# A change to a kernel

A Trainium2 kernel in Tile for eight cores. Each change is traced through the code before it is run; then its result is given, and at the end why.

## The inputs

From the reference program:

~~~python
D_MODEL = 1024
BATCH = 1
SEQ = 512
DEPTH = 1
DEC_BATCH = 1
DEC_SEQ = 256
PAST_LEN = 128
GRID_W = 64
EPS = 1e-6
POOL_WIDTH = D_MODEL // 2
POOL_WINDOWS = (2, 4, 8, 16)
POOL_GROUPS = len(POOL_WINDOWS)
POOL_GROUP_DIM = POOL_WIDTH // POOL_GROUPS
HEAD_DIM = 64
N_Q_HEADS = 8
N_KV_HEADS = 2
GQA_GROUP = N_Q_HEADS // N_KV_HEADS
ATTN_WIDTH = N_Q_HEADS * HEAD_DIM
KV_WIDTH = N_KV_HEADS * HEAD_DIM
MIX_WIDTH = POOL_WIDTH + ATTN_WIDTH
IN_WIDTH = POOL_WIDTH + ATTN_WIDTH + 2 * KV_WIDTH
ROPE_HALF = HEAD_DIM // 2
ROPE_THETA = 10000.0
ATTN_SCALE = 1.0 / math.sqrt(HEAD_DIM)
Q_BLOCK = 128
PEER_HEADS = 8
PEER_NKEYS = 128
PEER_EXPERTS = PEER_NKEYS * PEER_NKEYS
PEER_KEY_DIM = 256
PEER_HALF = PEER_KEY_DIM // 2
PEER_TOPK = 16
PEER_CHUNK = 128
kernel_name = "hymba_pool_gqa_peer_encoder"
_drawn_inputs = setup_float32
def setup_float32(seed: int = 0) -> dict:
    key = jax.random.key(0)
    ks = jax.random.split(key, 15)
    f32 = jnp.float32
    nrm = lambda k, shape, s: jax.random.normal(k, shape, f32) * s
    return {
        "x_prompt": nrm(ks[0], (BATCH, SEQ, D_MODEL), 1.0),
        "x_sample": nrm(ks[1], (DEC_BATCH, DEC_SEQ, D_MODEL), 1.0),
        "norm1_g": 1.0 + nrm(ks[2], (DEPTH, D_MODEL), 0.02),
        "w_in": nrm(ks[3], (DEPTH, D_MODEL, IN_WIDTH), D_MODEL ** -0.5),
        "pool_w": nrm(ks[4], (DEPTH, POOL_GROUPS, POOL_GROUP_DIM, POOL_GROUP_DIM), POOL_GROUP_DIM ** -0.5),
        "pool_scale": 1.0 + nrm(ks[5], (DEPTH, POOL_WIDTH), 0.02),
        "q_norm_g": 1.0 + nrm(ks[6], (DEPTH, HEAD_DIM), 0.02),
        "k_norm_g": 1.0 + nrm(ks[7], (DEPTH, HEAD_DIM), 0.02),
        "w_out": nrm(ks[8], (DEPTH, MIX_WIDTH, D_MODEL), MIX_WIDTH ** -0.5),
        "norm2_g": 1.0 + nrm(ks[9], (DEPTH, D_MODEL), 0.02),
        "peer_wq": nrm(ks[10], (DEPTH, D_MODEL, PEER_HEADS * PEER_KEY_DIM), D_MODEL ** -0.5),
        "peer_subkeys": nrm(ks[11], (DEPTH, PEER_HEADS, 2, PEER_NKEYS, PEER_HALF), PEER_HALF ** -0.5),
        "peer_u": nrm(ks[12], (DEPTH, PEER_EXPERTS, D_MODEL), D_MODEL ** -0.5),
        "peer_v": nrm(ks[13], (DEPTH, PEER_EXPERTS, D_MODEL), PEER_HEADS ** -0.5),
    }
def setup_float32(seed=0):
    import zlib
    import numpy as np
    out = dict(_drawn_inputs(seed))
    spreads = {}
    factors = {'norm1_g': 2.779, 'pool_scale': 8.216, 'q_norm_g': 8.0, 'k_norm_g': 8.0, 'norm2_g': 21.362}
    for name, (base, spread) in spreads.items():
        noise = np.random.default_rng([zlib.crc32(name.encode()), seed]).standard_normal(out[name].shape)
        drawn = base * np.exp(spread * noise) if base else spread * noise
        out[name] = __import__('jax').numpy.asarray(drawn.astype(out[name].dtype))
    for name, factor in factors.items():
        out[name] = (out[name] * factor).astype(out[name].dtype)
    return out
def setup_inputs():
    return {k: jnp.asarray(v).astype(jnp.bfloat16) for k, v in setup_float32(0).items()}
~~~

## The kernel

This version passes the check below. Parts that the changes do not touch are left out, as marked.

~~~python
import numpy as np
from concourse import mybir, bass
F32 = mybir.dt.float32
F16 = mybir.dt.float16
BF16 = mybir.dt.bfloat16
I32 = mybir.dt.int32
ALU = mybir.AluOpType
ACTF = mybir.ActivationFunctionType
AX = mybir.AxisListType
GROUPS = [list(range(8))]
NC = 8
PP, SS = 64, 32
T = PP + SS
EPS = 1e-6
WINDOWS = (2, 4, 8, 16)
STAIR = ((0, 1, 16), (1, 2, 8), (2, 4, 5), (4, 8, 3), (8, 16, 1))
NCAND = sum((a1 - a0) * n for a0, a1, n in STAIR)
def input_shard_spec():
    chip = ("core_a", "core_b", "hbm")
    return {
        "peer_wq": (None, None, chip),
        "peer_subkeys": (None, chip, None, None, None),
# ... lines 23 to 33 stand in the diff
        sin = np.concatenate([-np.sin(ar), np.sin(ar), -np.sin(ac), np.sin(ac)], 1)
        tab[c] = np.concatenate([cos, sin], 1)
    return tab
def band_tables():
    tab = np.zeros((NC, 128, 4, T), np.float32)
# ... lines 39 to 45 stand in the diff
                if start + own + i < n:
# ... lines 47 to 53 stand in the diff
                    tab[c, base_row + i, g, col0 + i] -= 1.0
    return tab.astype(np.float16)
def bc(ap, shape, axis):
    return ap.unsqueeze(axis).to_broadcast(shape)
def kernel(tc, ins, outs):
    nc = tc.nc
    v, s, g, pe, sp = nc.vector, nc.scalar, nc.gpsimd, nc.tensor, nc.sync
    rope_d = nc.inline_tensor(rope_tables(), name="rope_tab")
    band_d = nc.inline_tensor(band_tables(), name="band_tab")
    id16_d = nc.inline_tensor(np.eye(128, dtype=np.float16), name="id16_tab")
    xp, xs_in = ins["x_prompt"], ins["x_sample"]
# ... lines 65 to 67 left out
    with ExitStack() as es:
        cp = es.enter_context(tc.sbuf_pool(name="const", bufs=1))
        big = es.enter_context(tc.sbuf_pool(name="big", bufs=1))
        pa = es.enter_context(tc.psum_pool(name="psA", bufs=2))
        pb = es.enter_context(tc.psum_pool(name="psB", bufs=4))
        kvP_all = big.tile([128, 2, NC, PP], F16, name="kvP_all")
        kvS_all = big.tile([128, 2, NC, SS], F16, name="kvS_all")
        xnP_all = big.tile([128, NC, 8, PP], F16, name="xnP_all")
        xnS_all = big.tile([128, NC, 8, SS], F16, name="xnS_all")
        sel = big.tile([128, 3, T], F16, name="sel")
        G_all = [big.tile([128, NC, 256], F16, name=f"G_all{j}") for j in range(6)]
        rcv = [big.tile([128, NC, 128], F16, name=f"rcv{j}") for j in range(6)]
        xnP_f, xnS_f = (t[:].rearrange("p r k t -> p (r k t)").bitcast(BF16) for t in (xnP_all, xnS_all))
# ... lines 81 to 105 stand in the diff
        for i in range(4):
            sp.dma_start(out=wA[:, 2 * i:2 * i + 2, 512:1024], in_=wi_r[:, 2 * i:2 * i + 2, 512:1024])
        for i in range(2):
            sp.dma_start(out=wA[:, 4 * i:4 * i + 4, 0:512], in_=wi_r[:, 4 * i:4 * i + 4, 0:512])
        qkg = cp.tile([T, 2, 64], BF16, name="qkg")
        def load_g(i, nm, n):
            g.dma_start(out=grow[i][0:n, :], in_=ins[nm][0, :].rearrange("(k p) -> k p", p=128))
        load_g(0, "norm1_g", 8)
# ... lines 114 to 125 stand in the diff
        load_g(1, "norm2_g", 8)
        pw = cp.tile([128, 4, 128], BF16, name="pw")
        g.dma_start(out=pw[:], in_=pool_w[0].rearrange("g i o -> i g o"))
        u_r = u[0].rearrange("(a p) d -> p a d", p=128)
        uR = []
        for j in range(6):
            f = G_all[j][:].rearrange("p r f -> p (r f)").bitcast(BF16)
            uR += [f[:, 0:1024], f[:, 1024:2048]]
        uR += [rcv[j][:].rearrange("p r f -> p (r f)").bitcast(BF16) for j in range(4)]
        def load_u(eng, i):
            if i < 6:
                f = G_all[i][:].rearrange("p r f -> p (r f)").bitcast(BF16).rearrange("p (a d) -> p a d", a=2)
                eng.dma_start(out=f, in_=u_r[:, 2 * i:2 * i + 2, :])
            else:
                for a in (2 * i, 2 * i + 1):
                    eng.dma_start(out=uR[a], in_=u_r[:, a, :])
        wB = big.tile([128, 8, 1024], BF16, name="wB", tag="wB")
# ... lines 143 to 145 left out
        eps = cp.tile([128, 1], F32, name="eps")
        v.memset(eps[:], EPS)
        ln64 = cp.tile([128, 1], F32, name="ln64")
        v.memset(ln64[:], -4.1588830833596715)
        ones = cp.tile([128, 128], BF16, name="ones")
        v.memset(ones[:], 1.0)
        idb = cp.tile([128, 128], BF16, name="idb")
        idf = cp.tile([128, 128], F32, name="idf")
        iota8 = cp.tile([128, 128, 8], F16, name="iota8")
        iotai = cp.tile([128, 4, 128], I32, name="iotai")
        uT = [big.tile([128, 8, 128], BF16, name=f"uT{a}") for a in range(16)]
        skT = big.tile([128, 2, 128], BF16, name="skT")
        half = [0]
        def fill(eng, n=1):
            for _ in range(n):
                a, h = divmod(half[0], 2)
                if a == 16:
                    return
                pt = pb.tile([128, 4, 128], BF16, name="ptu", tag="b")
                for k in range(4):
# ... lines 166 to 171 stand in the diff
        kvT = [cp.tile([128, 2, n], F16, name=f"kvT{n}") for n in (PP, SS)]
        with tc.sbuf_pool(name="mixer", bufs=1) as mp:
            v.tensor_copy(idb[:], id16)
            def gain(i, n):
                pg = pb.tile([128, n], BF16, name="pg", tag="b")
                pe.transpose(pg[:], grow[i][0:n, :], idb[0:n, 0:n])
                gT = cp.tile([128, n], F32, name=f"gT{i}")
                v.tensor_copy(gT[:], pg[:])
                return gT[:]
            g1 = gain(0, 8)
            hT = []
            for i in (0, 1):
                xT = pb.tile([128, 4, T], F32, name="xT", tag="b")
                for k in range(4):
                    pe.matmul(xT[:, k, :], x[0:T, (4 * i + k) * 128:(4 * i + k + 1) * 128], id16[0:T, 0:T], start=True, stop=True)
                h = mp.tile([128, 4, 128], F16, name=f"hT{i}")
                v.tensor_tensor(h[:, :, 0:T], xT[:], bc(g1[:, 4 * i:4 * i + 4], [128, 4, T], 2), ALU.mult)
                hT.append(h)
            junk = mp.tile([128, 1024], BF16, name="junk")
            ss1 = mp.tile([T, 1], F32, name="ss1")
            s.activation(junk[0:T, :], x[0:T, :], ACTF.Square, accum_out=ss1[:])
            L1 = mp.tile([T, 1], F32, name="L1")
            s.activation(L1[:], ss1[:], ACTF.Ln, scale=1.0 / 1024, bias=eps[0:T, :])
            rsq = mp.tile([T, 1], F32, name="rsq")
            s.activation(rsq[:], L1[:], ACTF.Exp, scale=-1.0, bias=ln64[0:T, :])
            rs1 = mp.tile([T, 1], F32, name="rs1")
            s.activation(rs1[:], L1[:], ACTF.Exp, scale=-0.5)
            lrs = mp.tile([T, 1], F32, name="lrs")
            v.tensor_scalar(lrs[:], L1[:], -0.5, None, ALU.mult)
            tabs = [mp.tile([T, 2, 64], F32, name=f"tabs{i}") for i in (0, 1)]
            def make_tabs(i, sc):
                v.scalar_tensor_tensor(tabs[i][:, 0, :], rope[:, 0:64], sc, qkg[:, i, :], ALU.mult, ALU.mult)
                for b in (0, 1):
                    f = lambda ap, bb: ap.rearrange("p (c b f) -> p c b f", c=2, b=2)[:, :, bb, :]
                    v.scalar_tensor_tensor(f(tabs[i][:, 1, :], b), f(rope[:, 64:128], b), sc, f(qkg[:, i, :], 1 - b),
# ... lines 207 to 215 stand in the diff
                for b in (0, 1):
                    f = lambda ap, bb: ap.rearrange("p (h c b f) -> p h c b f", c=2, b=2, f=16)[:, :, :, bb, :]
                    sn = f(tabs[ti][:, 1, :], b).to_broadcast([T, nh, 2, 16])
                    v.tensor_tensor(f(t2[:].rearrange("p h d -> p (h d)"), b), f(z, 1 - b), sn, ALU.mult)
                if between:
                    between()
                v.tensor_tensor(t1[:], z.rearrange("p (h d) -> p h d", d=64),
                                bc(tabs[ti][:, 0, :], [T, nh, 64], 1), ALU.mult)
                v.tensor_tensor(t1[:], t1[:], t2[:], ALU.add)
                return t1
            def head_scale(ss, nh, nm):
                rr = mp.tile([T, nh], F32, name="rr" + nm)
                s.activation(rr[:], ss, ACTF.Ln, scale=rsq[:], bias=eps[0:T, :])
                s.activation(rr[:], rr[:], ACTF.Exp, scale=-0.5, bias=lrs[:])
                return rr
            kv16 = mp.tile([T, 2, 128], F16, name="kv16")
# ... lines 232 to 239 stand in the diff
            ptk = pb.tile([128, 2, T], F16, name="ptk", tag="b")
            for k in range(8):
                if k == 6:
                    for i in (0, 1):
                        pe.transpose(ptk[:, i, :], kv16[:, i, :], id16[0:T, 0:T])
# ... lines 245 to 254 stand in the diff
            wait_kv = [send(dst[:], kt[:], repeat="R p c t -> S p c R t") for dst, kt in zip((kvP_all, kvS_all), kvT)]
            load_u(sp, 0)
            for i in range(2):
                sp.dma_start(out=wB[:, 4 * i:4 * i + 4, :], in_=wo_r[:, 4 * i:4 * i + 4, :])
            sp.dma_start(out=wqt[:], in_=wq[0].rearrange("(k p) n -> p k n", p=128))
            sp.dma_start(out=skR[:], in_=sk[0, 0].rearrange("p k e -> k p e"))
            for i in (1, 2, 3, 4):
# ... lines 262 to 270 stand in the diff
            q16 = [mp.tile([T, 2, 2, 64], F16, name=f"q16{hh}") for hh in (0, 1)]
# ... lines 272 to 308 stand in the diff
                for kv in (0, 1):
                    r = slice(kv * 64, kv * 64 + 64)
                    ps = pa.tile([128, 512], F32, name="sp2", tag=f"a{kv}")
# ... lines 312 to 318 stand in the diff
            nm = [mp.tile([128, 1], F32, name=f"nm{i}") for i in range(6)]
            l = [mp.tile([128, 1], F32, name=f"l{i}") for i in range(6)]
            dg = [mp.tile([128, 128], F16, name=f"dg{i}") for i in range(6)]
            def smax(i):
                v.tensor_reduce(nm[i][:], S[i], AX.X, ALU.max, negate=True)
                s.activation(p[i][:], S[i], ACTF.Exp, bias=nm[i][:], accum_out=l[i][:])
            def diag(i):
                v.reciprocal(l[i][:], l[i][:])
                v.tensor_scalar(dg[i][:], id16, l[i][:], None, ALU.mult)
            pps = [None] * 6
            def transp(i):
                pps[i] = pb.tile([128, nblk[i], 128], F32, name="ptp", tag="b")
                for b in range(nblk[i]):
# ... lines 332 to 347 stand in the diff
                pe.matmul(ps[:], qTs[r].rearrange("p h t -> p (h t)"),
# ... lines 349 to 383 stand in the diff
                    pe.matmul(ops[:, 2 * kv + j].rearrange("p h t -> p (h t)"), V2[:, b, kv].rearrange("p r d -> p (r d)"),
                              PT[i][:, b, :], start=b == 0, stop=b == 3)
            mixA = mp.tile([128, 4, T], F16, name="mixA")
            for h in (0, 1):
                r = slice(h * 64, h * 64 + 64)
                (s.copy if h else v.tensor_copy)(mixA[r, :, 0:PP], ops[r, :, h, :])
            ops2 = pb.tile([128, 2, 2, 2, 32], F32, name="ops2", tag="b")
            for kv in (0, 1):
                for b in range(2):
                    pe.matmul(ops2[:, kv].rearrange("p a h t -> p (a h t)"), V2[:, 4 + b, kv].rearrange("p r d -> p (r d)"),
                              PT[4 + kv][:, b, :], start=b == 0, stop=b == 1)
            for h in (0, 1):
# ... lines 396 to 404 stand in the diff
            for dh in (0, 1):
                for db in range(4):
                    for k in range(4):
                        pe.matmul(x1T[dh][:, db, 0:T], wB[:, 4 + k, (4 * dh + db) * 128:(4 * dh + db + 1) * 128], mixA[:, k, :],
                                  start=False, stop=k == 3 and db == 3)
                s.activation(sqx[dh][:], x1T[dh][:, :, 0:T], ACTF.Square)
                v.tensor_tensor(xg[dh][:], x1T[dh][:, :, 0:T], bc(g2[:, 4 * dh:4 * dh + 4], [128, 4, T], 2), ALU.mult)
            for db in range(8):
                pe.matmul(ss2[:], ones[:], sqx[db // 4][:, db % 4, :], start=db == 0, stop=db == 7)
            rs2 = mp.tile([128, T], F32, name="rs2")
            s.activation(rs2[:], ss2[:], ACTF.Ln, scale=1.0 / 1024, bias=eps[:])
            s.activation(rs2[:], rs2[:], ACTF.Exp, scale=-0.5)
            for dst, t0, t1 in ((xnTS, PP, T), (xnTP, 0, PP)):
                for dh in (0, 1):
                    v.tensor_tensor(dst[:, 4 * dh:4 * dh + 4, :], xg[dh][:, :, t0:t1], bc(rs2[:, t0:t1], [128, 4, t1 - t0], 1), ALU.mult)
                if t0:
                    wait_S = send(xnS_all[:], xnTS[:], repeat="R p k t -> S p R k t")
                else:
                    wait_P = send(xnP_all[:], xnTP[:], repeat="R p k t -> S p R k t")
            for i in (0, 1):
                s.copy(x1s[:, :, 4 * i:4 * i + 4].rearrange("p t b -> p b t"), x1T[i][:, :, 0:T])
        v.memset(uR[10][0:1, 0:1], 0.0)
        for i in range(5, 8):
            load_u(sp, i)
        v_r = vv[0].rearrange("(a p) d -> p a d", p=128)
        vA = big.tile([128, 10, 1024], BF16, name="vA", tag="wA")
        for i in range(2):
            sp.dma_start(out=vA[:, 5 * i:5 * i + 5, :], in_=v_r[:, 5 * i:5 * i + 5, :])
        vB = big.tile([128, 6, 1024], BF16, name="vB", tag="wB")
        sp.dma_start(out=vB[:], in_=v_r[:, 10:16, :])
        def vblk(a):
            return vA[:, a, :] if a < 10 else vB[:, a - 10, :]
        for i in range(8):
            fill(s if i % 2 else v)
        pts = pb.tile([128, 2, 128], BF16, name="skp", tag="b")
        for i in range(2):
# ... lines 441 to 446 stand in the diff
        def head_q(dst, src, n):
            for hf in (0, 1):
                ps = pb.tile([128, n], F32, name="qps", tag="b")
                for k in range(8):
                    pe.matmul(ps[:], wqt[:, k, hf * 128:(hf + 1) * 128], src[:, :, k, :], start=k == 0, stop=k == 7)
                (v.tensor_copy if hf else s.copy)(dst[:, hf, :], ps[:])
        sE = rp.tile([128, 6, 2, 128], I32, name="sE")
        sv = rp.tile([128, 6, 2, 16], F32, name="sv")
        def top(tl, src):
            ps = pb.tile([128, 2, 2, 128], F32, name="sps", tag="b")
            for jj, t in enumerate(tl):
                for hf in (0, 1):
                    pe.matmul(ps[:, jj, hf, :], src[:, hf, (t % 4) * 128:(t % 4) * 128 + 128], skT[:, hf, :], start=True, stop=True)
            v.scalar_tensor_tensor(sE[:, tl[0]:tl[0] + 2].rearrange("p a c b -> p (a c b)"),
                                   ps[:].bitcast(I32).rearrange("p a c b -> p (a c b)"), -128,
                                   iotai[:].rearrange("p a b -> p (a b)"), ALU.bitwise_and, ALU.bitwise_or)
            rows = [(sE[:, t, hf, :].bitcast(F32), sv[:, t, hf, :]) for t in tl for hf in (0, 1)]
            tmp = [rp.tile([128, 128], F32, name="tmp", tag="tmp", bufs=4) for _ in rows]
# ... lines 465 to 468 left out
            for (row, o), t in zip(rows, tmp):
                v.max(out=o[:, 8:16], in_=t[:])
        wait_S()
        head_q(qT2[1], xnS_all, 256)
        fill(s, 2)
        top((4, 5), qT2[1])
        wait_P()
# ... lines 476 to 482 stand in the diff
            v.tensor_scalar(c1[:], svi[:, :, 0, :], 127, 7, ALU.bitwise_and, ALU.logical_shift_left)
            v.tensor_scalar(c2[:], svi[:, :, 1, :], 127, None, ALU.bitwise_and)
            mx = rp.tile([128, 6, 1], F32, name="mx")
            v.tensor_scalar(mx[:], sv[:, :, 0, 0:1], 1.0 / 64, None, ALU.add)
            d1 = rp.tile([128, 6, 16], F32, name="d1")
            d2 = rp.tile([128, 6, 16], F32, name="d2")
            v.tensor_tensor(d1[:], sv[:, :, 0, :], mx[:].to_broadcast([128, 6, 16]), ALU.subtract)
            v.tensor_tensor(d2[:], sv[:, :, 1, :], sv[:, :, 1, 0:1].to_broadcast([128, 6, 16]), ALU.subtract)
            cand = rp.tile([128, 6, NCAND], F32, name="cand")
            code = rp.tile([128, 6, NCAND], I32, name="code")
            off = 0
            for a0, a1, nb in STAIR:
                na = a1 - a0
                shp = [128, 6, na, nb]
                for dst, p1, p2, op in ((cand, d1, d2, ALU.add), (code, c1, c2, ALU.bitwise_or)):
                    v.tensor_tensor(dst[:, :, off:off + na * nb].rearrange("p h (a b) -> p h a b", a=na),
                                    p1[:, :, a0:a1].unsqueeze(3).to_broadcast(shp),
                                    p2[:, :, 0:nb].unsqueeze(2).to_broadcast(shp), op)
                off += na * nb
            v.scalar_tensor_tensor(cand[:].bitcast(I32).rearrange("p a b -> p (a b)"),
                                   cand[:].bitcast(I32).rearrange("p a b -> p (a b)"), -16384,
                                   code[:].rearrange("p a b -> p (a b)"), ALU.bitwise_and, ALU.bitwise_or)
            cv = rp.tile([128, 6, 16], F32, name="cv")
            rest = rp.tile([128, 6, NCAND], F32, name="rest")
            for h in range(6):
                v.max(out=cv[:, h, 0:8], in_=cand[:, h, :])
            for h in range(6):
                v.match_replace(out=rest[:, h, :], in_to_replace=cv[:, h, 0:8], in_values=cand[:, h, :], imm_value=-3.0e38)
            for h in range(6):
                v.max(out=cv[:, h, 8:16], in_=rest[:, h, :])
# ... lines 513 to 518 stand in the diff
            v.reciprocal(cw[:], cw[:])
            v.scalar_tensor_tensor(cw[:].rearrange("p a b -> p (a b)"), th[:].rearrange("p a b -> p (a b)"), 1.0,
                                   cw[:].rearrange("p a b -> p (a b)"), ALU.add, ALU.mult)
            ii = rp.tile([128, 2, 6, 16], I32, name="ii")
            v.tensor_scalar(ii[:, 0], cvi, 7, 127, ALU.logical_shift_right, ALU.bitwise_and)
            v.tensor_scalar(ii[:, 1], cvi, 127, None, ALU.bitwise_and)
            sel_t = rp.tile([128, 6, 3, 16], F16, name="sel_t")
            v.tensor_copy(sel_t[:, :, 0:2, :].rearrange("p h i k -> p i h k"), ii[:])
            zs = rp.tile([128, 6, 1], F32, name="zs")
# ... lines 528 to 533 stand in the diff
            selT = rp.tile([48, NC, T], F16, name="selT")
            v.tensor_copy(selT[:, :, 0:PP], pts[:, 0:4, :].rearrange("p a (b t) -> p (a b) t", b=2))
            v.tensor_copy(selT[:, :, PP:T], pts[:, 4:6, :].rearrange("p a (b t) -> p (a b) t", b=4))
            return send(sel[:], selT[:].rearrange("p s t -> p (s t)"), rearrange="R (i k) (S t) -> S (R k) i t", sizes={"i": 3})
        gp = es.enter_context(tc.sbuf_pool(name="gates", bufs=2))
        x1g = cp.tile([128, 6, 128], F32, name="x1g")
        waits = [None] * 6
        def gate_batches():
            for j in range(6):
                gs = big.tile([128, 128, 16], F16, name="gs", tag="uraw", bufs=3)
                for hf in (0, 1):
                    t0 = 16 * j + 8 * hf
                    oo = (rp, big)[hf].tile([128, 2, 128, 8], F16, name="oo", tag=("sE", "wqt")[hf])
                    o1, o2 = oo[:, 0], oo[:, 1]
                    shp = [128, 128, 8]
                    v.tensor_tensor(o2, iota8[:], bc(sel[:, 1, t0:t0 + 8], shp, 1), ALU.is_equal)
                    v.tensor_tensor(o1, iota8[:], bc(sel[:, 0, t0:t0 + 8], shp, 1), ALU.is_equal)
                    v.tensor_tensor(o1, o1, bc(sel[:, 2, t0:t0 + 8], shp, 1), ALU.mult)
                    for q in (0, 1):
                        ps = pb.tile([128, 4, 128], F32, name="gps", tag="b")
                        for i in range(4):
                            pe.matmul(ps[:, i, :], o2[:, :, 4 * q + i], o1[:, :, 4 * q + i], start=True, stop=True)
                        t1 = 8 * hf + 4 * q
                        s.copy(gs[:, :, t1:t1 + 4].rearrange("p i t -> p t i"), ps[:])
                        if (hf, q) == (1, 1):
# ... lines 559 to 583 stand in the diff
                        pe.transpose(ps[:, j, :], x1s[:, 16 * (3 * jj + j):16 * (3 * jj + j) + 16, :].rearrange("p t b -> p (t b)"), idf[:])
                    s.copy(x1g[:, 3 * jj:3 * jj + 3, :], ps[:])
        def product(j):
            waits[j]()
            at = big.tile([128, 16, NC, 16], F16, name="at", tag="uraw", bufs=3)
            o = 16 * j if j < 4 else 16 * (j - 4)
            hv = hidg[:, :, 0:512] if j < 4 else hidg[:, :, 512:768]
            hv = hv.rearrange("p a (r t) -> p a r t", r=NC)[:, :, :, o:o + 16]
            gv = G_all[j][:].rearrange("p r (a t) -> p a r t", a=16)
            v.tensor_tensor(at[:], hv, gv, ALU.mult)
            return at
        def finish(j):
            rwaits[j]()
            sm = gp.tile([128, 128], F32, name="sm", tag="sm")
# ... lines 598 to 631 stand in the diff
~~~

## The check

Each version is built for the chip and then run in the instruction-level simulator with its race detector on. The run must end, and the outputs must be finite and agree with the reference within bounds. A version can fail by a data race, a semaphore race, a deadlock, NaN or inf, wrong values, a read of memory that it has not written, or a refusal by the build. The simulator fills memory that was never written with NaN and refuses most reads of bytes that still belong to an earlier tile. Tile gives a tile its slot at its first write; tiles of one tag take their slots in the order in which the code first writes them, while other ready work may be reordered; a deadlock over slots is found when the kernel is built.

## Change 1, to the kernel above

~~~diff
--- before.py
+++ after.py
@@ -23,11 +23,12 @@
         "peer_u": (None, chip, None),
         "peer_v": (None, chip, None),
     }
+SORD = np.concatenate([np.arange(0, SS, 2), np.arange(1, SS, 2)])
 def rope_tables():
     inv = 1.0 / (10000.0 ** (np.arange(0, 32, 2, dtype=np.float32) / 32))
     tab = np.zeros((NC, T, 128), np.float32)
     for c in range(NC):
-        pos = np.concatenate([PP * c + np.arange(PP), SS * c + np.arange(SS)])
+        pos = np.concatenate([PP * c + np.arange(PP), SS * c + SORD])
         row, col = (pos // 64).astype(np.float32), (pos % 64).astype(np.float32)
         ar, ac = row[:, None] * inv, col[:, None] * inv
         cos = np.concatenate([np.cos(ar), np.cos(ar), np.cos(ac), np.cos(ac)], 1)
@@ -39,7 +40,8 @@
     for c in range(NC):
         for n, own, base_row, halo_row, col0 in ((512, PP, 0, T, 0), (256, SS, PP, T + 16, PP)):
             start = own * c
-            where = {start + i: base_row + i for i in range(own)}
+            order = np.arange(own) if own == PP else SORD
+            where = {start + int(t): base_row + i for i, t in enumerate(order)}
             for i in range(8):
                 if start - 8 + i >= 0:
                     where[start - 8 + i] = halo_row + i
@@ -47,7 +49,7 @@
                     where[start + own + i] = halo_row + 8 + i
             for g, w in enumerate(WINDOWS):
                 for i in range(own):
-                    t = start + i
+                    t = start + int(order[i])
                     lo, hi = max(t - w // 2, 0), min(t + w - w // 2, n)
                     for s in range(lo, hi):
                         tab[c, where[s], g, col0 + i] += 1.0 / (hi - lo)
@@ -81,25 +83,33 @@
         fin_all = [(xnP_f if j < 4 else xnS_f)[:, 1024 * (j % 4):1024 * (j % 4) + 1024].rearrange("p (r c) -> p r c", r=NC)
                    for j in range(6)]
         shared = [kvP_all, kvS_all, xnP_all, xnS_all, sel] + G_all + rcv
-        cc = es.enter_context(tc.collective(replica_groups=GROUPS, sems=5 + 18, shared_outs=[t[:] for t in shared]))
+        cc = es.enter_context(tc.collective(replica_groups=GROUPS, sems=5 + 20, shared_outs=[t[:] for t in shared]))
         es.enter_context(tc.manual_schedule())
         sems = iter(cc.sems)
         def send(dst_ap, src_ap, **pat):
             sem = next(sems)
             n = cc.remote_dma_broadcast_einops(dst_ap, src_ap, remote_sem=sem, **pat)
             return lambda: cc.wait_inc(sem, n, acquire=[dst_ap])
+        s.preload_act_table_set("natural_log_exp_and_others")
         id16t = cp.tile([128, 128], F16, name="id16t")
         s.dma_start(out=id16t[:], in_=id16_d[:])
         id16 = id16t[:]
         pid = s.partition_id()
         rope = cp.tile([T, 128], F32, name="rope")
         s.dma_start(out=rope[:], in_=rope_d[bass.ds(pid, 1), :, :].rearrange("o p f -> (o p) f"))
-        s.preload_act_table_set("natural_log_exp_and_others")
+        left, right = (pid + 7) % 8, (pid + 1) % 8
+        xh = cp.tile([32, 1024], BF16, name="xh")
+        s.dma_start(out=xh[0:8, :], in_=xp[0, bass.ds(left * PP + PP - 8, 8), :])
+        s.dma_start(out=xh[8:16, :], in_=xp[0, bass.ds(right * PP, 8), :])
+        s.dma_start(out=xh[16:24, :], in_=xs_in[0, bass.ds(left * SS + SS - 8, 8), :])
+        s.dma_start(out=xh[24:32, :], in_=xs_in[0, bass.ds(right * SS, 8), :])
         grow = [cp.tile([8, 128], BF16, name=f"grow{i}") for i in range(3)]
         x = cp.tile([128, 1024], BF16, name="x")
         pid = sp.partition_id()
         sp.dma_start(out=x[0:PP, :], in_=xp[0, bass.ds(pid * PP, PP), :])
-        sp.dma_start(out=x[PP:T, :], in_=xs_in[0, bass.ds(pid * SS, SS), :])
+        for e in (0, 1):
+            sp.dma_start(out=x[PP + 16 * e:PP + 16 * e + 16, :],
+                         in_=xs_in[0].rearrange("(n e) d -> n e d", e=2)[bass.ds(pid * 16, 16), e, :])
         wA = big.tile([128, 8, 1280], BF16, name="wA", tag="wA")
         wi_r = w_in[0].rearrange("(k p) n -> p k n", p=128)
         sp.dma_start(out=wA[:, :, 1024:1280], in_=wi_r[:, :, 1024:1280])
@@ -114,12 +124,6 @@
         g.dma_start(out=qkg[:, 1, :], in_=ins["k_norm_g"][0, :].partition_broadcast(T))
         g.dma_start(out=qkg[:, 0, :], in_=ins["q_norm_g"][0, :].partition_broadcast(T))
         pid = g.partition_id()
-        left, right = (pid + 7) % 8, (pid + 1) % 8
-        xh = cp.tile([32, 1024], BF16, name="xh")
-        g.dma_start(out=xh[0:8, :], in_=xp[0, bass.ds(left * PP + PP - 8, 8), :])
-        g.dma_start(out=xh[8:16, :], in_=xp[0, bass.ds(right * PP, 8), :])
-        g.dma_start(out=xh[16:24, :], in_=xs_in[0, bass.ds(left * SS + SS - 8, 8), :])
-        g.dma_start(out=xh[24:32, :], in_=xs_in[0, bass.ds(right * SS, 8), :])
         band = cp.tile([128, 4, T], F16, name="band")
         g.dma_start(out=band[:], in_=band_d[bass.ds(pid, 1), :, :, :].rearrange("o p w f -> (o p) w f"))
         load_g(2, "pool_scale", 4)
@@ -166,6 +170,13 @@
                     pe.transpose(pt[:, k, :], uR[a][:, (4 * h + k) * 128:(4 * h + k + 1) * 128], idb[:])
                 (s.copy if eng is s else v.tensor_copy)(uT[a][:, 4 * h:4 * h + 4], pt[:])
                 half[0] += 1
+        wsrc = cp.tile([128, 512], BF16, name="wsrc")
+        v.memset(wsrc[:], 0.0)
+        def warm(n):
+            pt = pb.tile([128, 512], F32, name="warm", tag="b")
+            for _ in range(n):
+                pe.matmul(pt[:], wsrc[:, 0:128], wsrc[:], start=True, stop=True)
+        warm(8)
         x1s = cp.tile([128, T, 8], F32, name="x1s")
         xnTP = cp.tile([128, 8, PP], F16, name="xnTP")
         xnTS = cp.tile([128, 8, SS], F16, name="xnTS")
@@ -207,9 +218,18 @@
                                            ALU.mult, ALU.mult)
             make_tabs(1, 1.0)
             make_tabs(0, 0.125)
+            xhT = pb.tile([128, 8, 32], F32, name="xhT", tag="b")
+            for k in range(8):
+                pe.matmul(xhT[:, k, :], xh[:, k * 128:(k + 1) * 128], id16[0:32, 0:32], start=True, stop=True)
             zK = pb.tile([T, 256], F32, name="zK", tag="b")
             for k in range(8):
                 pe.matmul(zK[:], hT[k // 4][:, k % 4, 0:T], wA[:, k, 1024:1280], start=k == 0, stop=k == 7)
+            for i in (0, 1):
+                v.tensor_tensor(hT[i][:, :, T:128], xhT[:, 4 * i:4 * i + 4], bc(g1[:, 4 * i:4 * i + 4], [128, 4, 32], 2), ALU.mult)
+            ssh = mp.tile([128, 1], F32, name="ssh")
+            rs0 = mp.tile([128, 1], F32, name="rs0")
+            s.copy(rs0[0:T, :], rs1[:])
+            s.activation(junk[T:128, :], xh[:], ACTF.Square, accum_out=ssh[T:128, :])
             def rope_parts(z, nh, ti, nm, between=None):
                 t1 = mp.tile([T, nh, 64], F32, name="t1" + nm)
                 t2 = mp.tile([T, nh, 64], F32, name="t2" + nm)
@@ -232,8 +252,10 @@
             ssk = mp.tile([T, 2], F32, name="ssk")
             for h in (0, 1):
                 s.activation(junk[0:T, 0:64], zK[:, 64 * h:64 * h + 64], ACTF.Square, accum_out=ssk[:, h:h + 1])
+            s.activation(kv16[:, 1, :], zK[:, 128:256], ACTF.Copy, scale=rs1[:])
             rrk = head_scale(ssk[:], 2, "k")
-            s.activation(kv16[:, 1, :], zK[:, 128:256], ACTF.Copy, scale=rs1[:])
+            s.activation(rs0[T:128, :], ssh[T:128, :], ACTF.Ln, scale=1.0 / 1024, bias=eps[T:128, :])
+            s.activation(rs0[T:128, :], rs0[T:128, :], ACTF.Exp, scale=-0.5)
             tk = rope_parts(zK[:, 0:128], 2, 1, "k")
             v.tensor_tensor(kv16[:, 0, :].rearrange("p (h d) -> p h d", h=2), tk[:], bc(rrk[:], [T, 2, 64], 2), ALU.mult)
             zQ = [pb.tile([T, 256], F32, name=f"zQ{hh}", tag="b") for hh in (0, 1)]
@@ -245,10 +267,6 @@
                 rhs = wA[:, k, 512:1024].rearrange("p (k hh n) -> p hh k n", k=2, hh=2)
                 for hh in (0, 1):
                     pe.matmul(zQ[hh][:], hT[k // 4][:, k % 4, 0:T], rhs[:, hh], start=k == 0, stop=k == 7)
-            ssh = mp.tile([128, 1], F32, name="ssh")
-            rs0 = mp.tile([128, 1], F32, name="rs0")
-            s.copy(rs0[0:T, :], rs1[:])
-            s.activation(junk[T:128, :], xh[:], ACTF.Square, accum_out=ssh[T:128, :])
             v.tensor_copy(kvT[0][:], ptk[:, :, 0:PP])
             v.tensor_copy(kvT[1][:], ptk[:, :, PP:T])
             v.memset(uR[0][0:1, 0:1], 0.0)
@@ -262,9 +280,7 @@
                 load_u(sp, i)
             g.iota(iotai[:], pattern=[[0, 4], [1, 128]], base=0, channel_multiplier=0)
             g.iota(iota8[:], pattern=[[1, 128], [0, 8]], base=0, channel_multiplier=0, allow_small_or_imprecise_dtypes=True)
-            xhT = pb.tile([128, 8, 32], F32, name="xhT", tag="b")
-            for k in range(8):
-                pe.matmul(xhT[:, k, :], xh[:, k * 128:(k + 1) * 128], id16[0:32, 0:32], start=True, stop=True)
+            warm(2)
             qTp = [mp.tile([128, 2, PP], F16, name=f"qTp{hh}") for hh in (0, 1)]
             qTs = mp.tile([128, 4, SS], F16, name="qTs")
             ssq = [mp.tile([T, 4], F32, name=f"ssq{hh}") for hh in (0, 1)]
@@ -272,37 +288,37 @@
             sqq = [mp.tile([T, 4, 64], F32, name=f"sqq{hh}") for hh in (0, 1)]
             for hh in (0, 1):
                 s.activation(sqq[hh][:], zQ[hh][:].rearrange("p (h d) -> p h d", d=64), ACTF.Square)
+            zP = pb.tile([128, 512], F32, name="zP", tag="b")
             for k in range(8):
-                s.activation(hT[k // 4][:, k % 4, T:128], xhT[:, k, :], ACTF.Copy, scale=g1[:, k:k + 1])
-            s.activation(rs0[T:128, :], ssh[T:128, :], ACTF.Ln, scale=1.0 / 1024, bias=eps[T:128, :])
-            s.activation(rs0[T:128, :], rs0[T:128, :], ACTF.Exp, scale=-0.5)
-            zP = pb.tile([128, 512], F32, name="zP", tag="b")
-            def pool_z(k0, k1):
-                for k in range(k0, k1):
-                    pe.matmul(zP[:], hT[k // 4][:, k % 4, :], wA[:, k, 0:512], start=k == 0, stop=k == 7)
-            pool_z(0, 3)
-            ptv = pb.tile([128, 6, 128], F16, name="ptv", tag="b")
+                pe.matmul(zP[:], hT[k // 4][:, k % 4, :], wA[:, k, 0:512], start=k == 0, stop=k == 7)
+            ptv = pa.tile([128, 6, 128], F16, name="ptv", tag="a0")
             V2 = mp.tile([128, 6, 2, 2, 64], F16, name="V2")
             ptv_r = ptv[:].rearrange("p b (k d) -> p b k d", k=2)
+            for w in wait_kv:
+                w()
             for hh in (0, 1):
                 tq = rope_parts(zQ[hh][:], 4, 0, f"q{hh}", lambda: v.tensor_reduce(ssq[hh][:], sqq[hh][:], AX.X, ALU.add))
                 rrq = head_scale(ssq[hh][:], 4, f"q{hh}")
+                if hh == 0:
+                    for b in range(4):
+                        pe.transpose(ptv[:, b, :], kvP_all[:, 1, 2 * b:2 * b + 2, :].rearrange("p r t -> p (r t)"), id16)
+                    for b in range(2):
+                        pe.transpose(ptv[:, 4 + b, :], kvS_all[:, 1, 4 * b:4 * b + 4, :].rearrange("p r t -> p (r t)"), id16)
                 v.tensor_tensor(q16[hh][:].rearrange("p j k d -> p k j d"), tq[:].rearrange("p (k j) d -> p k j d", k=2),
                                 bc(rrq[:].rearrange("p (k j) -> p k j", k=2), [T, 2, 2, 64], 3), ALU.mult)
+            zp16 = mp.tile([128, 512], F16, name="zp16")
             for hh in (0, 1):
                 ptq = pb.tile([128, 2, T], F16, name="ptq", tag="b")
                 for j in range(2):
                     pe.transpose(ptq[:, j, :], q16[hh][:, j].rearrange("p k d -> p (k d)"), id16[0:T, 0:T])
-                v.tensor_copy(qTp[hh][:], ptq[:, :, 0:PP])
-                (s.copy if hh else v.tensor_copy)(qTs[:, 2 * hh:2 * hh + 2, :], ptq[:, :, PP:T])
+                eng = v.tensor_copy if hh else s.copy
+                eng(qTp[hh][:], ptq[:, :, 0:PP])
+                eng(qTs[:, 2 * hh:2 * hh + 2, :], ptq[:, :, PP:T])
                 if hh == 0:
-                    for w in wait_kv:
-                        w()
-                    for b in range(4):
-                        pe.transpose(ptv[:, b, :], kvP_all[:, 1, 2 * b:2 * b + 2, :].rearrange("p r t -> p (r t)"), id16)
-                    for b in range(2):
-                        pe.transpose(ptv[:, 4 + b, :], kvS_all[:, 1, 4 * b:4 * b + 4, :].rearrange("p r t -> p (r t)"), id16)
+                    s.activation(zp16[:], zP[:], ACTF.Copy, scale=rs0[:])
                     s.copy(V2[:, :, :, 0, :], ptv_r)
+                    s.copy(V2[:, :, :, 1, :], ptv_r)
+                    warm(2)
             g2, psc = gain(1, 8), gain(2, 4)
             S = [None] * 4
             for j in (0, 1):
@@ -312,7 +328,9 @@
                     pe.matmul(ps[:], qTp[j][r].rearrange("p h t -> p (h t)"),
                               kvP_all[r, 0].rearrange("p r t -> p (r t)"), start=True, stop=True)
                     S[2 * j + kv] = ps[:]
-            pool_z(3, 8)
+            dps = pb.tile([128, 4, T], F32, name="dps", tag="b")
+            for w in range(4):
+                pe.matmul(dps[:, w, :], zp16[:, w * 128:(w + 1) * 128], band[:, w, :], start=True, stop=True)
             nblk = [4, 4, 4, 4, 2, 2]
             p = [mp.tile([128, 128 * n], F16, name=f"p{i}") for i, n in enumerate(nblk)]
             PT = [mp.tile([128, n, 128], F16, name=f"PT{i}") for i, n in enumerate(nblk)]
@@ -332,16 +350,20 @@
                     pe.matmul(pps[i][:, b, :], p[i][:, b * 128:(b + 1) * 128], dg[i][:], start=True, stop=True)
             def evac(i, eng):
                 (s.copy if eng is s else v.tensor_copy)(PT[i][:], pps[i][:])
+            def early(k0, k1):
+                for db in range(8):
+                    for k in range(k0, k1):
+                        pe.matmul(x1T[db // 4][:, db % 4, 0:T], wB[:, k, db * 128:(db + 1) * 128], mixP[:, k, :], start=False, stop=False)
             smax(0)
             smax(1)
             smax(2)
             diag(0)
             transp(0)
             smax(3)
+            dT = mp.tile([128, 4, T], F16, name="dT")
+            s.copy(dT[:], dps[:])
             diag(1)
             transp(1)
-            zp16 = mp.tile([128, 512], F16, name="zp16")
-            s.activation(zp16[:], zP[:], ACTF.Copy, scale=rs0[:])
             for kv in (0, 1):
                 r = slice(kv * 64, kv * 64 + 64)
                 ps = pa.tile([128, 256], F32, name="sp3", tag=f"a{kv}")
@@ -349,35 +371,31 @@
                           kvS_all[r, 0].rearrange("p r t -> p (r t)"), start=True, stop=True)
                 S.append(ps[:])
             evac(0, v)
+            yps = pb.tile([128, 4, T], F32, name="yps", tag="b")
+            for w in range(4):
+                pe.matmul(yps[:, w, :], pw[:, w, :], dT[:, w, :], start=True, stop=True)
             smax(4)
             diag(2)
             transp(2)
             evac(1, s)
             smax(5)
-            dps = pb.tile([128, 4, T], F32, name="dps", tag="b")
-            for w in range(4):
-                pe.matmul(dps[:, w, :], zp16[:, w * 128:(w + 1) * 128], band[:, w, :], start=True, stop=True)
-            dT = mp.tile([128, 4, T], F16, name="dT")
-            s.copy(dT[:], dps[:])
+            mixP = mp.tile([128, 4, T], F16, name="mixP")
+            v.tensor_tensor(mixP[:], yps[:], bc(psc, [128, 4, T], 2), ALU.mult)
+            x1T = [pa.tile([128, 4, 128], F32, name=f"x1T{i}", tag=f"a{i}") for i in (0, 1)]
+            for db in range(8):
+                pe.matmul(x1T[db // 4][:, db % 4, 0:T], x[0:T, db * 128:(db + 1) * 128], id16[0:T, 0:T], start=db % 4 == 0, stop=False)
             diag(3)
             transp(3)
             evac(2, v)
-            yps = pb.tile([128, 4, T], F32, name="yps", tag="b")
-            for w in range(4):
-                pe.matmul(yps[:, w, :], pw[:, w, :], dT[:, w, :], start=True, stop=True)
             diag(4)
             evac(3, s)
-            v.tensor_copy(V2[:, :, :, 1, :], ptv_r)
             transp(4)
-            mixP = mp.tile([128, 4, T], F16, name="mixP")
-            v.tensor_tensor(mixP[:], yps[:], bc(psc, [128, 4, T], 2), ALU.mult)
+            early(0, 2)
             diag(5)
             transp(5)
-            evac(4, s)
-            evac(5, v)
-            x1T = [pa.tile([128, 4, 128], F32, name=f"x1T{i}", tag=f"a{i}") for i in (0, 1)]
-            for db in range(8):
-                pe.matmul(x1T[db // 4][:, db % 4, 0:T], x[0:T, db * 128:(db + 1) * 128], id16[0:T, 0:T], start=db % 4 == 0, stop=False)
+            evac(4, v)
+            evac(5, s)
+            early(2, 4)
             ops = pb.tile([128, 4, 2, 64], F32, name="ops", tag="b")
             for i, (j, kv) in enumerate(((0, 0), (0, 1), (1, 0), (1, 1))):
                 for b in range(4):
@@ -396,9 +414,6 @@
                 r = slice(h * 64, h * 64 + 64)
                 (s.copy if h else v.tensor_copy)(
                     mixA[r, :, PP:T].rearrange("p (k a) t -> p k a t", k=2), ops2[r, :, :, h, :])
-            for db in range(8):
-                for k in range(4):
-                    pe.matmul(x1T[db // 4][:, db % 4, 0:T], wB[:, k, db * 128:(db + 1) * 128], mixP[:, k, :], start=False, stop=False)
             sqx = [mp.tile([128, 4, T], BF16, name=f"sqx{i}") for i in (0, 1)]
             xg = [mp.tile([128, 4, T], F32, name=f"xg{i}") for i in (0, 1)]
             ss2 = pb.tile([128, T], F32, name="ss2", tag="b")
@@ -441,6 +456,10 @@
             pe.transpose(pts[:, i, :], skR[:, i, :], idb[:])
         v.tensor_copy(skT[:], pts[:])
         v.tensor_copy(idf[:], id16)
+        ownsum = cp.tile([128, 16], F16, name="ownsum")
+        ownf = cp.tile([128, 16], F32, name="ownf")
+        v.tensor_reduce(ownf[:], id16.rearrange("p (r q) -> p q r", r=NC), AX.X, ALU.add)
+        v.tensor_copy(ownsum[:], ownf[:])
         rp = es.enter_context(tc.sbuf_pool(name="route", bufs=1))
         hidg = rp.tile([128, 16, 768], F16, name="hidg")
         qT2 = [rp.tile([128, 2, n * NC], F16, name=f"qT2{n}") for n in (PP, SS)]
@@ -476,7 +495,7 @@
         head_q(qT2[0], xnP_all, 512)
         top((0, 1), qT2[0])
         top((2, 3), qT2[0])
-        def route():
+        def route_a():
             svi = sv[:].bitcast(I32)
             c1 = rp.tile([128, 6, 16], I32, name="c1")
             c2 = rp.tile([128, 6, 16], I32, name="c2")
@@ -513,6 +532,9 @@
             cvi = cv[:].bitcast(I32)
             cw = rp.tile([128, 6, 16], F32, name="cw")
             v.tensor_scalar(cw[:].bitcast(I32), cvi, -16384, 8192, ALU.bitwise_and, ALU.bitwise_or)
+            return cv, cw
+        def route_b(cv, cw):
+            cvi = cv[:].bitcast(I32)
             th = rp.tile([128, 6, 16], F32, name="th")
             s.activation(th[:], cw[:], ACTF.Tanh, scale=0.5)
             v.tensor_scalar(cw[:], th[:], -1.0, 1.0, ALU.mult, ALU.add)
@@ -528,6 +550,8 @@
             v.tensor_reduce(zs[:], cw[:], AX.X, ALU.add)
             v.reciprocal(zs[:], zs[:])
             v.tensor_tensor(sel_t[:, :, 2, :], cw[:], zs[:].to_broadcast([128, 6, 16]), ALU.mult)
+            return sel_t
+        def route_c(sel_t):
             pts = pb.tile([48, 6, 128], F16, name="pts", tag="b")
             for i in range(6):
                 pe.transpose(pts[:, i, :], sel_t[:, i].rearrange("p i k -> p (i k)"), id16)
@@ -559,25 +583,29 @@
                             waits[j] = send(G_all[j][:], gs[:].rearrange("p i t -> p (i t)"), rearrange="R p (S e) -> S p R e")
                         yield
         gb = gate_batches()
-        G0 = 7
+        cands = route_a()
         for a in range(16):
             ps = pa.tile([128, 512], F32, name="hps", tag="a0")
             for k in range(8):
                 pe.matmul(ps[:], uT[a][:, k, :], xnP_all[:, :, k, :], start=k == 0, stop=k == 7)
             s.activation(hidg[:, a, 0:512], ps[:], ACTF.Gelu)
-            if a >= G0:
+            if a == 3:
+                sel_t = route_b(*cands)
+            elif a == 4:
+                route_c(sel_t)()
+            elif a >= 6:
                 next(gb)
             fill(s)
             ps = pa.tile([128, 256], F32, name="hps", tag="a1")
             for k in range(8):
                 pe.matmul(ps[:], uT[a][:, k, :], xnS_all[:, :, k, :], start=k == 0, stop=k == 7)
             s.activation(hidg[:, a, 512:768], ps[:], ACTF.Gelu)
-            if a >= G0:
+            if a >= 6:
+                next(gb)
+            if a >= 12:
                 next(gb)
             fill(s)
-            if a == G0 - 2:
-                route()()
-            if a == 3:
+            if a == 2:
                 for jj in (0, 1):
                     ps = pb.tile([128, 3, 128], F32, name="xgp", tag="b")
                     for j in range(3):
@@ -598,34 +626,59 @@
             v.tensor_reduce(sm[:], rcv[j][:].rearrange("p r c -> p c r"), AX.X, ALU.add)
             fin = gp.tile([128, 128], BF16, name="fin", tag="fin")
             v.tensor_tensor(fin[:], sm[:], x1g[:, j, :], ALU.add)
+            if j == 4:
+                return send(fin_all[j], fin[:], repeat="R (q b) c -> S (R q) b c", sizes={"b": 8})
             return send(fin_all[j], fin[:], repeat="R p c -> S p R c")
         def store(j, w):
             w()
-            o = outs[0][0] if j < 4 else outs[1][0]
-            m = 16 * j if j < 4 else 16 * (j - 4)
-            o = o.rearrange("(r m) (b c) -> m b r c", r=NC, b=8)[m:m + 16]
-            sp.dma_start(out=o.rearrange("m b r c -> (m b) r c"), in_=fin_all[j])
+            if j < 4:
+                o = outs[0][0].rearrange("(r m) (b c) -> m b r c", r=NC, b=8)[16 * j:16 * j + 16]
+                sp.dma_start(out=o.rearrange("m b r c -> (m b) r c"), in_=fin_all[j])
+            else:
+                o = outs[1][0].rearrange("(n e) c -> n e c", e=2)[:, j - 4, :]
+                sp.dma_start(out=o, in_=fin_all[j].rearrange("p r c -> p (r c)"))
         rwaits = [None] * 6
+        rcv5 = rcv[5][:].rearrange("p r c -> p (r c)").rearrange("p (h c) -> p h c", h=2)
+        fin5 = fin_all[5].rearrange("p r c -> p (r c)").rearrange("p (h c) -> p h c", h=2)
+        lw, pfs = [], []
         at = product(0)
         pend = None
         for j in range(6):
             stage = big.tile([128, 1024], F16, name="stage", tag=f"uT{j}")
-            nxt = product(j + 1) if 0 < j < 5 else None
+            nxt = product(j + 1) if j < 5 else None
             for h in (0, 1):
                 ps = pa.tile([128, 512], F32, name="opsum", tag=f"a{h}")
                 for a in range(16):
                     pe.matmul(ps[:], at[:, a].rearrange("p r t -> p (r t)"),
                               vblk(a)[:, h * 512:(h + 1) * 512], start=a == 0, stop=a == 15)
-                    if j == 0 and a % 4 == 3:
-                        next(gb, None)
                 if h == 0 and j:
                     if pend:
                         store(*pend)
                     pend = (j - 1, finish(j - 1))
-                (v.tensor_copy if h else s.copy)(stage[:, h * 512:(h + 1) * 512], ps[:])
-            if j == 0:
-                nxt = product(1)
+                if j < 5:
+                    (v.tensor_copy if h else s.copy)(stage[:, h * 512:(h + 1) * 512], ps[:])
+                    continue
+                c = slice(h * 512, h * 512 + 512)
+                s.copy(stage[:, h * 512:h * 512 + 256], ps[:, 0:256])
+                v.tensor_copy(stage[:, h * 512 + 256:h * 512 + 512], ps[:, 256:512])
+                lw.append(send(rcv5[:, h], stage[:, c], rearrange="R (S q) c -> S (R q) c"))
+                pf = pb.tile([16, 512], F32, name="pf", tag="b")
+                for i in range(4):
+                    pe.matmul(pf[:, i * 128:(i + 1) * 128], x1s[:, 80:96, 4 * h + i], idf[:], start=i == 0, stop=False)
+                pfs.append(pf)
             at = nxt
-            rwaits[j] = send(rcv[j][:], stage[:], rearrange="R (S q) (b c) -> S (q b) R c", sizes={"b": 8})
+            if j < 5:
+                rwaits[j] = send(rcv[j][:], stage[:], rearrange="R (S q) (b c) -> S (q b) R c", sizes={"b": 8})
         store(*pend)
-        store(5, finish(5))
+        for h in (0, 1):
+            lw[h]()
+            pf = pfs[h]
+            pe.matmul(pf[:], ownsum[:], rcv5[:, h], start=False, stop=True)
+            fl = gp.tile([16, 512], BF16, name="fl", tag="fl")
+            s.copy(fl[:, 0:256], pf[:, 0:256])
+            v.tensor_copy(fl[:, 256:512], pf[:, 256:512])
+            lw[h] = send(fin5[:, h], fl[:], repeat="R q c -> S (R q) c")
+        for h in (0, 1):
+            lw[h]()
+            o = outs[1][0].rearrange("(n e) c -> n e c", e=2)[:, 1, h * 512:h * 512 + 512]
+            sp.dma_start(out=o, in_=fin5[:, h])
~~~

### Trace

1. Hunks in order.
 - SORD puts the sample tokens in even-then-odd order in `rope_tables`, `band_tables` and the load of `x[PP:T]`.
 - Collective sems go from 5+18 to 5+20.
 - The `xh` loads move from the `g` queue to the `s` queue, and the table preload moves up.
 - `wsrc` and `warm` are new (tag b).
 - `xhT`, `ssh` and `rs0` move earlier; the halo part of `hT` is now written by `v`.
 - `ptv` moves from tag b to a0; `zP`, `zp16`, `dps`, `yps`, `mixP`, `x1T` move earlier; `early` is new.
 - `ownsum` and `ownf` are new; `route` splits in three, run before the loop, at a==3 and at a==4.
 - Gates start at a=6, with three steps per trip from a=12.
 - Batch 5 ends in two halves: `rcv5`, `pf`, `fl`, `fin5`.

2. Token order. Row 64+i of core c holds sample token 32c+SORD[i]. The load for e=0 takes n=16c..16c+15, token 2n, into rows 64..79; e=1 fills rows 80..95. Rope positions use the same order. In the band, `where` maps token to row by the same order, `t = start + int(order[i])`, and the halo rows stay natural, as their loads do. Attention keys and values share one permutation. Orders agree.

3. Halo. `xh` is filled by four `s` DMAs with an `s.partition_id()`; `pid = g.partition_id()` remains for `band`. `v.tensor_tensor(hT[i][:, :, T:128], xhT[:, 4 * i:4 * i + 4], ...)` has one PSUM input and one SBUF input, both [128,4,32]; that is legal. `zP` reads hT after it. `rs0[0:T]` and `rs0[T:128]` are written before `zp16` reads `rs0[:]`.

4. Tag b, four slots. In the order of first writes: warm, pg, xT twice, xhT, zK, zQ twice, ptk, warm, zP, ptq0, warm, ptq1, pg, pg, dps, ptp0, ptp1, yps, ptp2, ptp3, ptp4, ptp5, ops. Could one wait on later work of its own queue?
 - zQ0 is read by rope on `v` and the square on `s`; neither needs the PE after zP.
 - The second pg waits for ptq0, copied by `s`; ptp2 waits for `s.copy(dT[:], dps[:])`, which comes after exp 3, whose scores precede dps on the PE.
 - ptp5 waits for mixP's read of yps, already issued.
 None of these releases needs PE work after the write that waits for it, so no cycle.

5. Tags a0 and a1, two slots each. a0: ptv, sp2 (j=0), sp2 (j=1, after both V2 copies), sp3 (after smax 0), x1T0 (after smax 2). a1: sp2, sp2, sp3 (after smax 1), x1T1 (after smax 3). `smax(3)` precedes x1T. In x1T only db 0 and 4 start, one per 2 KiB bank, so the other columns overwrite on cleared bits and `early` adds. `early` runs after mixP exists. The bank arithmetic holds.

6. Space is near the limit.
 - big: 15936 + G 24576 + rcv 12288 + wA 20480 + wB 16384 + uT 32768 + skT 512 + uraw 12288 + wqt and skR about 4608 = 139840.
 - const, with wsrc 1024, ownsum 32, ownf 64: 22144.
 - route: hidg 24576, qT2 3072, sE 6144, sv 768, tmp 2048, the rest about 9568: 46176.
 - gates: sm 1024, fin 512, fl 2048: 3584.
 The sum is 211744 against about 208 KiB. It fits by about 1.2 KiB, if the left-out lines allocate nothing more.

7. The tail. Sends: 2 kv, 2 xn, 1 sel, 6 G, 5 rcv, 5 fin, 2 + 2 halves = 25 = 5+20. `"R (S q) c -> S (R q) c"` puts source R, token q on partition 16R+q. `ownsum[p,q]` is 1 where p mod 16 = q, so its matmul sums over R. `pf` first takes `x1s[:, 80:96, 4 * h + i]` times `idf`, start only at i=0, one bank. The later matmul adds over all 512 columns, the right result. `fin5` rows are n=16R+q, stored to odd tokens; batch 4 gives `(R q) b c`, the even ones. The layout is right.

8. Tail reuse. `fin_all` overlays `xnP_all` and `xnS_all`, read by the hidden matmuls. A core sends fin only after rcv data from all cores, which follows their loops through `product`. That orders it.

9. Can a peer's gate write reach `G_all[j]` while the owner still needs `uR`? `G_all[j]` holds uR[2j] and uR[2j+1]; `fill` transposes them on the PE. Before the loop ten halves are filled, 8 + `fill(s, 2)`, then two per trip.
 - Before: `route()()` ran at the end of a=5, after 10+12=22 halves. Its transposes follow those fills on the PE, where the Trainium skill's tensor engine page says MATMULs complete in program order, and a transpose is a MATMUL. So receiving every core's sel proves halves 0..21 done, uR[0..10].
 - uR[11], halves 22 and 23, belongs to G_all[5]. Gates gave 18 steps in the loop, and the last six came after `product(0)`, which waits for G_all[0] from all; that data came after a=7. So all six buffers were ordered.

10. After the change `route_c` runs at a==4 before that trip's first fill: 10+2*4 = 18 halves, so sel proves only uR[0..8].
 - G_all[0..3] are uR[0..7], covered.
 - G_all[4] needs uR[9], halves 18 and 19, filled after route_c at a=4.
 - G_all[5] needs halves 20..23, filled at a=5.
 Gate steps: 2 per trip for a=6..15 is 20, plus 4 from a>=12, total 24. Every G send is issued before `at = product(0)`, so no `waits[j]()` stands between sel and the sends of G_all[4] and G_all[5].

11. Does another line close it? The sends' data come from `sel`, `iota8` and the sender's own PE. `uraw` slots are freed by local sends. `wait_S` and `wait_P` precede the loop. The rcv buffers, uR[12..15], are sent after waits on G_all[1] and later, which come from a=9 on; they are covered. Hence on printed lines core X's write to core Y's G_all[4] is ordered with Y's reads of uR[9] only if `remote_dma_broadcast_einops` itself makes the sender wait for the receiver's readiness at that point. Its body is not printed. A peer has several trips of slack in time, but time is not order. The Trainium skill's overview says engines synchronize only through semaphores.

12. Remaining places. `route_b` reads `cw` from route_a; `oo` takes the slots of sE and wqt after their last readers; the x1g transposes at a==2 read a finished x1s. These are sound.

13. Weighing: layouts, slots, banks and counts hold, and space fits narrowly. The one open fault is the lost ordering of G_all[4] and G_all[5] against late `fill` reads on another core. A race detector should report it unless the send carries its own ready signal. The forecast is a data race, with considerable doubt.

Verdict before the run: it fails with a data race (chance of passing: 46 in 100).

### Result

The version failed with a data race.

~~~text
concourse.bass_interp.WorkerRaceCondition: Worker process crashed during simulation: 1 (exit code 1), 2 (exit code 1), 3 (exit code 1), 4 (exit code 1), 5 (exit code 1), 7 (exit code 1), 8 (exit code 1)
Worker 1 raised bass_rust.RaceCondition: Multi-core race on G_all4_115: prior op issued by core 0, current op issued by core 5 (detected on core 0)
WRITE(G_all4_115) without proper synchronization with prior op READ(G_all4_115) which is core 0 PE instruction #821, but this WRITE is only synchronized with core 0 PE instructions through #816.
Prior Instruction I-2686 :  PE Ldweights in=[dt.bfloat16@G_all4_115_set+1280:[[2048, 128], [1, 128]]] is_transpose=True tile_size=(128, 128) tile_position=(0, 0)  layer=timed_kernel
Current Instruction I-1538 :  PL RemoteDMABroadcastHostgenTriggerAnt wait:S[Activation_88]>=125 out=[dt.float16@G_all4_115_set:[[2048, 128], [1, 2048]]] in=[dt.float16@gs_1485_set:[[2048, 128], [1, 2048]]] contiguous_bytes=512 remote_sem=110 remote_sem_name=collective_9_88 local_sem_update=SyncUpdate(sync_type='semaphore', id=147, ant_name='DMAHOSTGEN2_88', update_mode='sem-add-imm', update_value=16, update_reg=None) src_stride_d=512 src_stride_i=262144 src_stride_j=0 dst_stride_s=512 dst_stride_i=262144 dst_stride_j=0 dim_i=128 dim_j=1 dst_shared=False cce=0 cce_dtype=0 replica_group_size=8 p [cut]
Prior Instruction Traceback:
File "kernel.py", line 598, in kernel
fill(s)
File "kernel.py", line 170, in fill
pe.transpose(pt[:, k, :], uR[a][:, (4 * h + k) * 128:(4 * h + k + 1) * 128], idb[:])
Current Instruction Traceback:
File "kernel.py", line 604, in kernel
next(gb)
File "kernel.py", line 583, in gate_batches
~~~

## Trying a fix

Step 10 found it: G_all4 is G_all[4], offset 1280 is uR[9] with k=2 of half 18, read by core 0's PE #821; core 5's gate send knows PE only through #816. Halves 18 to 23 must precede route_c's transposes, which covers G_all[5] too.

~~~diff
--- before.py
+++ after.py
@@ -593,4 +593,5 @@
                 sel_t = route_b(*cands)
             elif a == 4:
+                fill(s, 6)
                 route_c(sel_t)()
             elif a >= 6:
~~~

At a==4, 18 halves become 24 before the sel transposes, so receiving every core's sel proves uR[0..11] read, hence all six G buffers. Later fills stop at 32 halves, and the rcv buffers are cleared of reads earlier. Each ptu slot is freed by an `s` copy that needs only issued transposes, and no space or semaphore is added. What remains is a fault in the new tail that the race hid. Chance of passing: 80 in 100.

The patched version passed the check.

The pass bears out that halves 0 to 23 before `route_c` order all six gate buffers; the patched version was not run on a chip. It cures the fault. It adds no fill: the 32 halves now end at a=7 instead of a=10. It gives up the spacing of six fills between the hidden matmuls, and `sel` leaves behind them. The share for `G_all[5]`, halves 20 to 23, was not tested alone. The run showed no fault in the new tail, which the try had named as what remained.

## Why change 1 failed

The rule, from the message, is that a remote write must be ordered after the peer's read. Here only `sel` carries that order, and it proves just the fills ahead of `route_c`'s transposes on the PE. Formerly `route()()` came at the end of a=5, after 22 halves, so uR[9] was covered.

On a chip only the checker objects, as far as shown: the write comes ten trips after the read, and no run shows a core lagging that far (not run).

The trace in hindsight. The forecast of a data race was right. Steps 9 to 11 decided it. The result settles step 11's doubt whether the broadcast waits for the receiver: it gave no such ordering.

Step 10 is false in "halves 20..23, filled at a=5": a=4 fills 18 and 19, a=5 fills 20 and 21, a=6 fills 22 and 23. The conclusion for `G_all[5]` stands; the message names only `G_all[4]`, and the patched version has neither exposure, since 24 halves precede `route_c`. Step 6's space total rests partly on left-out lines.

To carry over. When an exchange that peers rely on moves earlier, recount which reads of a buffer the peers overwrite precede it on the sender's queue, and check each later remote write against that count and against any other wait on the peers that stands before it.
